# A change to a kernel

A Trainium2 kernel in raw Bass. Each change is traced through the code before it is run; then its result is given, and at the end why.

## The inputs

From the reference program:

~~~python
D_MODEL = 1024
BATCH = 1
SEQ = 1024
DEPTH = 1
DEC_BATCH = 8
DEC_SEQ = 1
PAST_LEN = 2048
PAGE_SIZE = 128
HEAD_DIM = 64
DIL_GROUPS = ((128, 1), (512, 4), (2048, 16))
N_GROUPS = 3
HEADS_PER_GROUP = 4
N_DIL_HEADS = N_GROUPS * HEADS_PER_GROUP
DIL_WIDTH = N_DIL_HEADS * HEAD_DIM
DIL_OUT = HEADS_PER_GROUP * HEAD_DIM
BLOCK = 128
POOL_WINDOWS = (2, 4, 8, 16)
POOL_GROUP = 128
POOL_WIDTH = POOL_GROUP * len(POOL_WINDOWS)
POOL_STATE = max(POOL_WINDOWS) - 1
MEM_LEN = 256
MEM_HEADS = 4
MEM_HEAD_DIM = 128
MEM_WIDTH = MEM_HEADS * MEM_HEAD_DIM
N_BUCKETS = 32
MAX_DISTANCE = 2048
D_FF = 2816
N_BRANCH = 3
IN_COLS = 3 * DIL_WIDTH + POOL_WIDTH + MEM_WIDTH + N_BRANCH * D_MODEL
EPS = 1e-6
NEG_INF = -1e30
kernel_name = "hybrid_dilated_pool_memory_decoder_step"
_drawn_inputs = setup_inputs
def setup_inputs(seed: int = 0) -> dict:
    key = jax.random.key(seed)
    ks = iter(jax.random.split(key, 40))
    f32 = jnp.float32
    def nrm(shape, scale):
        return jax.random.normal(next(ks), shape, f32) * scale
    def gain(shape):
        return 1.0 + nrm(shape, 0.1)
    D = D_MODEL
    inp = {}
    inp["x_prompt"] = nrm((BATCH, SEQ, D), 1.0)
    inp["x_sample"] = nrm((DEC_BATCH, DEC_SEQ, D), 1.0)
    for g, (win, dil) in enumerate(DIL_GROUPS):
        inp["cache_win%d_kv" % g] = nrm((DEPTH, DEC_BATCH, min(win, PAST_LEN), 2, HEADS_PER_GROUP, HEAD_DIM), 1.0)
    inp["state_pool"] = nrm((DEPTH, DEC_BATCH, POOL_STATE, POOL_WIDTH), 1.0)
    inp["cache_mem_kv"] = nrm((DEPTH, DEC_BATCH, MEM_LEN, 2, MEM_HEADS, MEM_HEAD_DIM), 1.0)
    inp["mem_prompt"] = nrm((BATCH, MEM_LEN, D), 1.0)
    inp["rel_bias"] = nrm((N_BUCKETS, N_DIL_HEADS), 0.5)
    inp["g_ffn1"] = gain((DEPTH, D))
    inp["w1_gate"] = nrm((DEPTH, D, D_FF), D ** -0.5)
    inp["w1_up"] = nrm((DEPTH, D, D_FF), D ** -0.5)
    inp["w1_down"] = nrm((DEPTH, D_FF, D), D_FF ** -0.5)
    inp["g_mix"] = gain((DEPTH, D))
    inp["w_in"] = nrm((DEPTH, D, IN_COLS), D ** -0.5)
    inp["w_pool"] = nrm((DEPTH, len(POOL_WINDOWS), POOL_GROUP, POOL_GROUP), POOL_GROUP ** -0.5)
    inp["pool_scale"] = gain((DEPTH, POOL_WIDTH))
    inp["g_mem"] = gain((DEPTH, D))
    inp["w_mem_kv"] = nrm((DEPTH, D, 2 * MEM_WIDTH), D ** -0.5)
    inp["w_oa"] = nrm((DEPTH, DIL_OUT, D), DIL_OUT ** -0.5)
    inp["w_ob"] = nrm((DEPTH, POOL_WIDTH, D), POOL_WIDTH ** -0.5)
    inp["w_oc"] = nrm((DEPTH, MEM_WIDTH, D), MEM_WIDTH ** -0.5)
    inp["w_out"] = nrm((DEPTH, D, D), D ** -0.5)
    inp["g_ffn2"] = gain((DEPTH, D))
    inp["w2_gate"] = nrm((DEPTH, D, D_FF), D ** -0.5)
    inp["w2_up"] = nrm((DEPTH, D, D_FF), D ** -0.5)
    inp["w2_down"] = nrm((DEPTH, D_FF, D), D_FF ** -0.5)
    inp["g_final"] = gain((D,))
    return inp
def setup_inputs(seed=0):
    import zlib
    import numpy as np
    out = dict(_drawn_inputs(seed))
    spreads = {}
    factors = {}
    for name, (base, spread) in spreads.items():
        noise = np.random.default_rng([zlib.crc32(name.encode()), seed]).standard_normal(out[name].shape)
        drawn = base * np.exp(spread * noise) if base else spread * noise
        out[name] = __import__('jax').numpy.asarray(drawn.astype(out[name].dtype))
    for name, factor in factors.items():
        out[name] = (out[name] * factor).astype(out[name].dtype)
    return out
~~~

## The kernel

This version passes the check below. Parts that the changes do not touch are left out, as marked.

~~~python
from contextlib import ExitStack
import numpy as np
import concourse.bass as bass
from concourse import mybir
F32 = mybir.dt.float32
F32R = mybir.dt.float32r
ALU = mybir.AluOpType
ACT = mybir.ActivationFunctionType
AX_X = mybir.AxisListType.X
P = 128
D = 1024
SEQ = 1024
NS = 8
T = SEQ + NS
KD = D // P
CHUNKS = ((0, 352), (352, 352), (704, 328))
NCH = len(CHUNKS)
CH = CHUNKS[0][1]
TB = SEQ // P
# ... lines 20 to 25 left out
    def __init__(self, eng, sem, base=0):
        self.eng, self.sem, self.base, self.n = eng, sem, base, 0
# ... lines 28 to 32 left out
def clear_semaphores(nc):
    nc.clear_and_free_semaphores(SEMS)
    SEMS.clear()
    nc.all_engine_barrier()
class Stage:
    def __init__(self, nc, name):
        self.nc, self.name, self.ctx = nc, name, ExitStack()
# ... lines 40 to 43 left out
    def sbuf(self, name, shape, dt=F32):
        return self.ctx.enter_context(self.nc.sbuf_tensor(f"{self.name}_{name}", shape, dt))
    def sem(self, name):
        sem = self.nc.alloc_semaphore(f"{self.name}_{name}")
        SEMS.append(sem)
        return sem
    def block(self):
        return self.ctx.enter_context(self.nc.Block())
def chunk(c):
    return slice(CHUNKS[c][0], CHUNKS[c][0] + CHUNKS[c][1])
def width(c):
    return slice(0, CHUNKS[c][1])
class Stream:
    def __init__(self, nc, ctx):
        self.raw = ctx.enter_context(nc.sbuf_tensor("stream_raw", [P, KD, 2 * P], F32))
        self.high, self.low = ([ctx.enter_context(nc.sbuf_tensor(f"stream_{part}{t}", [P, KD, P], F32R))
                                for t in range(2)] for part in ("high", "low"))
        self.arrived = nc.alloc_semaphore("stream_arrived")
        self.rounded = nc.alloc_semaphore("stream_rounded")
        self.split = nc.alloc_semaphore("stream_split")
        self.base = 0
    def load(self, sp, n, w, col, i=None):
# ... lines 66 to 82 left out
    def __init__(self, st, m, which):
        self.m, self.which = m, which
        self.high = st.sem("part_high")
        self.low = st.sem("part_low")
    def gain(self, k):
        return self.m.gain[:, self.which * KD + k:self.which * KD + k + 1]
    def scalar_high(self, act, k, c):
        act.activation(self.m.uh[:, k, chunk(c)], self.m.x[:, k, chunk(c)], ACT.Copy,
                       scale=self.gain(k)).then_inc(self.high, 1)
    def vector_low(self, dve, count, k, c):
        dve.wait_ge(self.high, count)
        dve.scalar_tensor_tensor(self.m.ul[:, k, chunk(c)], self.m.x[:, k, chunk(c)], self.gain(k),
                                 self.m.uh[:, k, chunk(c)].bitcast(F32), ALU.mult, ALU.subtract).then_inc(self.low, 1)
def load_tokens(nc, m, i, gains, first):
    with Stage(nc, "load") as st:
# ... lines 98 to 104 left out
        rows = st.sbuf("table", [NG * HG, NG, 384])
        parts = Parts(st, m, G_FFN1)
# ... lines 107 to 112 left out
        taken = st.sem("taken")
        ones_set = st.sem("ones_set")
        squared = st.sem("squared")
        shifted = st.sem("shifted")
        rooted = st.sem("rooted")
# ... lines 118 to 122 left out
        m.bias_stored = st.sem("stored")
        block = st.block()
# ... lines 125 to 182 left out
        def _(act):
            def square(s):
                b = order_b[s]
                act.wait_ge(tok_in[b], 16)
                if s >= 2:
                    act.wait_ge(squared, s - 1)
                act.activation(junk[0:size(b), s % 2, :], tok[0:size(b), b, :], ACT.Square,
                               accum_out=stat[0:size(b), 0, b:b + 1]).then_inc(squared, 1)
            def root(s):
                b = order_b[s]
# ... lines 193 to 199 stand in the diff
            for b in range(TB):
                square(b + 1)
                root(b)
                if b == 3:
# ... lines 204 to 211 stand in the diff
            act.wait_ge(spread, TB + 1)
# ... lines 213 to 216 left out
        def _(dve):
# ... lines 218 to 231 left out
            def low(c, half):
                for k in range(4 * half, 4 * half + 4):
                    parts.vector_low(dve, KD * c + k + 1, k, c)
# ... lines 235 to 242 left out
            for b in range(TB):
                diagonal(b)
                for half in range(2):
                    n = 2 * b + half
                    dve.wait_ge(turned, n + 1)
                    dve.tensor_copy(m.x[:, 4 * half:4 * half + 4, b * P:(b + 1) * P],
                                    m.ps[:, 1 + n % 4, :].rearrange("p (k t) -> p k t", k=4)).then_inc(taken, 1)
# ... lines 250 to 259 stand in the diff
            dve.wait_ge(ones_set, 2)
            dve.tensor_copy(rows[:, :, 127:127 + REACH + 1],
                            m.ps[0:NG * HG, 7, 0:NG * (REACH + 1)].rearrange("h (g r) -> h g r", g=NG)).then_inc(bias_taken, 1)
# ... lines 263 to 286 stand in the diff
class Norm:
    def __init__(self, st, m, which, banks):
        self.m, self.banks = m, banks
        self.parts = Parts(st, m, which)
        self.sq = st.sbuf("sq", [P, 2, CH])
        self.ssum = st.sbuf("ssum", [P, T])
        self.squared = st.sem("squared")
        self.summed = st.sem("summed")
# ... lines 295 to 309 stand in the diff
        if self.banks[c] in self.banks[:c]:
            pe.wait_ge(self.rooted, self.banks.index(self.banks[c]) + 1)
        pe.matmul(self.m.ps[:, self.banks[c], width(c)], self.m.mean[:, :], self.ssum[:, chunk(c)],
                  start=True, stop=True).then_inc(self.meaned, 1)
    def scalar_root(self, act, c):
        act.wait_ge(self.meaned, c + 1)
        act.activation(self.m.rstd[:, chunk(c)], self.m.ps[:, self.banks[c], width(c)], ACT.Sqrt,
                       bias=self.m.eps[:, :]).then_inc(self.rooted, 1)
    def vector_invert(self, dve, c):
        dve.wait_ge(self.rooted, c + 1)
        dve.reciprocal(self.m.rstd[:, chunk(c)], self.m.rstd[:, chunk(c)]).then_inc(self.inverted, 1)
# ... lines 321 to 323 left out
DOWN_UNITS = NCH * KD
# ... lines 325 to 328 left out
def ffn(nc, m, name, w_gate, w_up, w_down, rest, next_norm, then):
    with Stage(nc, name) as st:
# ... lines 331 to 336 left out
        hid_h = st.sbuf("hid_h", [P, 2, T], F32R)
# ... lines 338 to 344 stand in the diff
        up_split = st.sem("up_split")
# ... lines 346 to 354 left out
        block = st.block()
        stream, base = m.stream, m.stream.base
        wg = w_gate.rearrange("a (k p) f -> p (a k) f", p=P)
# ... lines 358 to 363 stand in the diff
                sp.dma_start(raw_up[:, :, :], wu[:, :, bass.ts(i, 2 * P)]).then_inc(up_in, 16)
# ... lines 365 to 377 left out
        def _(pe):
            def pair(i, last_pair):
                for n in range(GU_UNITS):
# ... lines 381 to 388 stand in the diff
# ... lines 389 to 412 left out
        def _(act):
# ... lines 414 to 436 left out
            if norm:
# ... lines 438 to 447 stand in the diff
# ... lines 448 to 452 left out
# ... lines 453 to 460 stand in the diff
                if more:
                    low_up(i + 1, t)
# ... lines 463 to 469 stand in the diff
# ... lines 470 to 486 left out
                for n in range(DOWN_UNITS):
                    c, o = divmod(n, KD)
                    dve.wait_ge(down_done, i * DOWN_UNITS + (n + 1))
                    dve.scalar_tensor_tensor(m.x[:, o, chunk(c)], m.ps[:, 4 + n % 4, width(c)], 0.5, m.x[:, o, chunk(c)],
                                             ALU.mult, ALU.add).then_inc(down_added, 1)
                    if n == KD - 1 and (more or not norm):
                        low(i, 1, more)
# ... lines 494 to 510 stand in the diff
# ... lines 511 to 516 left out
        squared = st.sem("squared")
        shifted = st.sem("shifted")
        rooted = st.sem("rooted")
# ... lines 520 to 522 left out
        block = st.block()
# ... lines 524 to 529 left out
        def _(pe):
            for b in range(BLOCKS):
                if b >= 4:
                    pe.wait_ge(normed, b - 3)
                for k in range(KD):
                    last = pe.transpose(m.ps[rows(b), 2 * (b % 4) + k // 4, (k % 4) * P:(k % 4 + 1) * P],
                                        m.x[:, k, b * P:min((b + 1) * P, T)], m.ident[:, :])
                last.then_inc(turned, 1)
        @block.scalar
        def _(act):
            def square(b):
                act.wait_ge(turned, b + 1)
                if b >= 2:
                    act.wait_ge(squared, b - 1)
                act.activation(junk[rows(b), b % 2, :], flat(b), ACT.Square,
                               accum_out=stat[rows(b), 0, b:b + 1]).then_inc(squared, 1)
            square(0)
            for b in range(BLOCKS):
                if b + 1 < BLOCKS:
                    square(b + 1)
                act.wait_ge(shifted, b + 1)
                act.activation(stat[rows(b), 1, b:b + 1], stat[rows(b), 1, b:b + 1], ACT.Sqrt).then_inc(rooted, 1)
# ... lines 552 to 568 left out
        def _(sp):
            sp.dma_start(gain[:, :], g_final.partition_broadcast(P)).then_inc(gain_in, 16)
            for b in range(TB):
                sp.wait_ge(normed, b + 1)
                sp.dma_start(yp[:, b, :], tok[:, b, :]).then_inc(out_done, 16)
            sp.wait_ge(normed, BLOCKS)
            sp.dma_start(y_sample.rearrange("n a d -> (n a) d"), tok[0:NS, TB, :]).then_inc(out_done, 16)
            sp.wait_ge(out_done, 16 * BLOCKS)
GROUPS = ((128, 1), (512, 4), (2048, 16))
NG = len(GROUPS)
HG = 4
DH = 64
# ... lines 581 to 584 left out
MH = 4
MEM = 256
# ... lines 587 to 592 left out
RES = GW + 2 * HG
class Product:
    def __init__(self, st, m, w, cols, pairs, then, banks=2 * NCH):
        self.banks = banks
        self.m, self.w, self.cols, self.pairs, self.then = m, w, cols, pairs, then
        self.base = m.stream.base
        self.done = st.sem("product_done")
# ... lines 600 to 611 stand in the diff
                    pe.wait_ge(ready, c * KD + (k + 1))
                last = product(pe, self.m.ps[:, n % self.banks, width(c)], stream.high[t][:, k, :], stream.low[t][:, k, :],
                               self.m.uh[:, k, chunk(c)], self.m.ul[:, k, chunk(c)], k == 0, k == KD - 1)
# ... lines 615 to 623 stand in the diff
    def scalar(self, act):
        with act.Fori(0, self.pairs) as i:
            for t in range(2):
                self.scalar_next(act, i, t)
    def vector_start(self, dve):
        dve.sem_inc(self.taken, self.banks)
    def vector_pair(self, dve, i, take, after=None):
        for n in range(2 * NCH):
            t, c = divmod(n, NCH)
            dve.wait_ge(self.done, i * (2 * NCH) + (n + 1))
            take(dve, i, t, c, self.m.ps[:, n % self.banks, width(c)]).then_inc(self.taken, 1)
            if c == NCH - 1:
# ... lines 636 to 643 stand in the diff
        for i in range(self.pairs):
            self.tensor_pair(pe, i, after=lambda n: beside(i * (2 * NCH) + n))
    def vector_beside(self, dve, take, beside):
        self.vector_start(dve)
        for i in range(self.pairs):
            self.vector_pair(dve, i, take, after=lambda n: beside(i * (2 * NCH) + n))
    def close(self):
        self.m.stream.base += self.pairs
# ... lines 652 to 656 left out
def attention(nc, m, g, w_in, new_kv, then, side_job=None, rest=None):
# ... lines 658 to 660 left out
    with Stage(nc, f"att{g}") as st:
        qkv = st.sbuf("qkv", [P, 6, T])
        with Stage(nc, f"qkv{g}") as pt:
# ... lines 664 to 678 left out
            def _(sp):
                proj.load(sp)
            @block.tensor
            def _(pe):
# ... lines 683 to 689 stand in the diff
                    rest.scalar(act)
                if side:
                    side.scalar(act, proj)
                else:
# ... lines 694 to 705 stand in the diff
                    side.gpsimd(gp)
# ... lines 707 to 710 left out
# ... lines 711 to 718 stand in the diff
# ... lines 719 to 729 left out
        stored = st.sem("stored")
        block = st.block()
# ... lines 732 to 737 stand in the diff
        def _(sp):
# ... lines 739 to 744 left out
            for b in range(TB):
                for part in range(max(1, P // length)):
# ... lines 747 to 749 left out
                    if t_first >= SEQ - kept or g == 2:
# ... lines 751 to 753 left out
                        dst = kv_out.rearrange("(l r) c -> r l c", r=dil)[r, l0 - (SEQ - kept) // dil:l0 - (SEQ - kept) // dil + rows, :]
                        sp.dma_start(dst, kv[part * rows:(part + 1) * rows, b, :]).then_inc(stored, 16)
            for b in range(TB):
                sp.wait_ge(res_taken, b + 1)
                for part in range(max(1, P // length)):
# ... lines 759 to 766 stand in the diff
# ... lines 767 to 816 left out
        def _(act):
            def exps(b):
# ... lines 819 to 822 left out
# ... lines 823 to 828 stand in the diff
# ... lines 829 to 835 left out
        def _(dve):
# ... lines 837 to 845 left out
            def soft(b):
# ... lines 847 to 851 left out
                dve.scalar_tensor_tensor(logit[:, b % 2, :, w], src[:, :, w], DH ** -0.5, bias[:, :, w], ALU.mult,
                                         ALU.add).then_inc(logits, 1)
                dve.wait_ge(logits, b + 1)
                dve.tensor_reduce(res[:, b, GW + HG:GW + 2 * HG], logit[:, b % 2, :, w], AX_X,
                                  ALU.max).then_inc(maxed, 1)
# ... lines 857 to 862 stand in the diff
# ... lines 863 to 883 left out
        self.kt = st.sbuf("kt", [P, MH, MEM])
# ... lines 885 to 890 left out
        self.squared = st.sem("squared")
        self.shifted = st.sem("shifted")
        self.rooted = st.sem("rooted")
# ... lines 894 to 898 left out
        self.taken = st.sem("taken")
        self.kt_done = st.sem("kt_done")
        self.kt_taken = st.sem("kt_taken")
        self.stored = st.sem("stored")
# ... lines 903 to 979 left out
def merge(nc, m, name, branch, first, w_in, w_o, bh, bl, kt, then, late, side_job=None):
# ... lines 981 to 998 left out
        block = st.block()
        units = 2 * NCH
        pairs = KD // 2
# ... lines 1002 to 1052 left out
            def high(i, t):
                if t == 0:
                    act.wait_ge(o_in, (i + 1) * 16)
                act.activation(o_h[t][:, :, :], raw_o[:, :, t * P:(t + 1) * P], ACT.Copy).then_inc(o_high, 1)
# ... lines 1057 to 1082 left out
            def low(i, t):
                dve.wait_ge(o_high, i * 2 + (t + 1))
                dve.tensor_tensor(o_l[t][:, :, :], raw_o[:, :, t * P:(t + 1) * P], o_h[t][:, :, :].bitcast(F32),
                                  ALU.subtract).then_inc(o_split, 1)
# ... lines 1087 to 1131 left out
            def _(gp):
                side.gpsimd(gp)
        stream.base += pairs
def mix_out(nc, m, w_out, next_norm, then):
    with Stage(nc, "mix_out") as st:
        pairs = KD // 2
        proj = Product(st, m, w_out, lambda i: i * (2 * P), pairs, then)
        norm = Norm(st, m, next_norm, (6, 7, 6))
        mix_high = st.sem("mix_high")
        mix_low = st.sem("mix_low")
        block = st.block()
        units = 2 * NCH
# ... lines 1144 to 1146 left out
        def _(sp):
            proj.load(sp)
        @block.tensor
        def _(pe):
            def mean(n):
                if n > NCH:
                    norm.tensor_mean(pe, n - NCH - 1, (pairs - 1) * units + n)
            proj.tensor_pair(pe, 0, ready=mix_low)
            with pe.Fori(1, pairs - 1) as i:
                proj.tensor_pair(pe, i)
            proj.tensor_pair(pe, pairs - 1, after=mean)
            norm.tensor_mean(pe, NCH - 1, pairs * units)
# ... lines 1159 to 1179 left out
        def _(dve):
            proj.vector_start(dve)
            for n in range(NCH * KD):
                c, k = divmod(n, KD)
# ... lines 1184 to 1208 stand in the diff
def pool_values(nc, m, z, w_in, then, caches, new_kv):
    rows = NS * HG
    with Stage(nc, "samp") as st:
        proj = Product(st, m, w_in, lambda i: i * (2 * P) + Z_COL, NPOOL // 2, then, banks=NCH)
# ... lines 1213 to 1227 left out
        stored = st.sem("stored")
# ... lines 1229 to 1245 left out
        block = st.block()
# ... lines 1247 to 1254 left out
        def _(sp):
# ... lines 1256 to 1261 left out
            for g in range(NG):
                dst = new_kv[g].rearrange("a n t c h e -> (a n t) c (h e)")
                for side in range(2):
                    sp.dma_start(dst[:, side, :], tok[:, (1 + side) * QKV + g * GW:(1 + side) * QKV + (g + 1) * GW]
                                 ).then_inc(stored, 16)
            sp.wait_ge(new_scored, 1)
            with nc.allow_non_contiguous_dma(reason="96 scores"):
                for g in range(NG):
                    sp.dma_start(m.new_scores[:, :, g], new_score[:, g, :]).then_inc(new_out, 16)
# ... lines 1271 to 1276 stand in the diff
                if u == 0:
# ... lines 1278 to 1281 left out
                if 1 <= u <= 4:
                    pe.wait_ge(tok_taken, 5)
                    for n in range(2 * (u - 1), 2 * u):
                        if n >= 2:
                            pe.wait_ge(multiplied, n - 1)
                        for g in range(NG):
# ... lines 1288 to 1307 stand in the diff
                            v = 2 * QKV + g * GW + c * P
                            pe.matmul(m.ps[:, 5 + c, 0:rows], tok[:, v:v + P], new_p[:, g, :], start=g == 0, stop=False,
# ... lines 1310 to 1319 left out
        def _(dve):
            order = Count(dve, own)
            def beside(u):
# ... lines 1323 to 1342 left out
                if u == 5:
# ... lines 1344 to 1351 left out
                    new = new_score[:, :, :].rearrange("n g h -> n (g h)")
# ... lines 1353 to 1366 stand in the diff
                    dve.wait_ge(normal, 1)
                    for g in range(NG):
# ... lines 1369 to 1375 stand in the diff
                    dve.tensor_copy(new_p[:, :, :], m.ps[0:NS, 4, 0:NG * rows].rearrange("p (g r) -> p g r", g=NG)
                                    ).then_inc(cols_taken, 1)
                if u == 11:
                    dve.wait_ge(weighed, 1)
                    for c in range(2):
                        for half in range(2):
                            part = slice(half * DH, (half + 1) * DH)
                            src = m.ps[part, 5 + c, 0:rows].rearrange("p (n h) -> p h n", h=HG)[:, 2 * c + half, :]
                            dve.tensor_copy(m.s_att[part, c, :], src)
            dve.memset(z[:, :, 0:PAD], 0.0).then_inc(cleared, 1)
            proj.vector_beside(dve, take, beside)
        @block.scalar
# ... lines 1388 to 1399 stand in the diff
        hist = st.sbuf("hist", [NS * HIST, POOL_W])
# ... lines 1401 to 1406 left out
        part = st.sbuf("part", [P, TB, NG, RES])
# ... lines 1408 to 1416 left out
        taken = st.sem("taken")
        own = st.sem("own")
        ready = st.sem("ready")
# ... lines 1420 to 1423 left out
        summed = st.sem("summed")
        att_turned = st.sem("att_turned")
        att_copied = st.sem("att_copied")
        stored = st.sem("stored")
        block = st.block()
# ... lines 1429 to 1434 left out
        def _(gp):
# ... lines 1436 to 1441 stand in the diff
            gp.dma_start(new_pool_sample.rearrange("a n r c -> (a n r) c"), zstok[:, :]).then_inc(stored, 16)
            for k in range(NPOOL):
                gp.wait_ge(copied, NCH * (k + 1))
                gp.dma_start(m.pool_out[:, k, :], z[:, k, PAD:PAD + SEQ]).then_inc(stored, 16)
            gp.wait_ge(att_copied, 4)
            gp.dma_start(m.att_out, attended).then_inc(stored, 16)
            gp.wait_ge(stored, 16 * (3 + NPOOL))
        @block.sync
        def _(sp):
            proj.load(sp)
        @block.tensor
        def _(pe):
            def map_group(k):
                pe.wait_ge(ready, k + 1)
                for c in range(NCH):
                    n = k * NCH + c
                    if n >= 5:
                        pe.wait_ge(copied, n - 4)
                    pe.matmul(map_bank(n), w[:, k, :], z[:, k, PAD + CHUNKS[c][0]:PAD + CHUNKS[c][0] + CHUNKS[c][1]],
                              start=True, stop=True).then_inc(mapped, 1)
            def beside(u):
                if u == 0:
# ... lines 1464 to 1467 left out
                    for k in range(NPOOL):
# ... lines 1469 to 1477 stand in the diff
# ... lines 1478 to 1484 left out
        def _(act):
            def copy_group(k):
                act.wait_ge(mapped, NCH * (k + 1))
# ... lines 1488 to 1499 stand in the diff
# ... lines 1500 to 1509 left out
        def _(dve):
# ... lines 1511 to 1528 left out
            def beside(u):
# ... lines 1530 to 1568 left out
                if u == 6:
                    order.then_wait(dve.tensor_tensor(whole, whole, part[:, :, 1, 0:GW], ALU.add))
                if u == 7:
# ... lines 1572 to 1584 stand in the diff
        stat = st.sbuf("stat", [P, 2, 4, MH])
# ... lines 1586 to 1595 left out
        stored = st.sem("stored")
# ... lines 1597 to 1603 stand in the diff
                sp.dma_start(m.mem_out[:, :, b * P:(b + 1) * P], q[:, :, b * P:(b + 1) * P]).then_inc(stored, 16)
            sp.wait_ge(stored, 16 * TB)
# ... lines 1606 to 1810 left out
def decoder_step(nc, i, o):
    SEMS.clear()
    m = Memory()
    with ExitStack() as ctx:
        def sb(name, shape, dt=F32):
            return ctx.enter_context(nc.sbuf_tensor(name, shape, dt))
# ... lines 1817 to 1837 left out
        m.mem_kt = nc.dram_tensor("mem_kt", (P, MH, MEM), F32).ap()
# ... lines 1839 to 1843 left out
        w_in = i["w_in"].rearrange("a (k p) f -> p (a k) f", p=P)
        w_out = i["w_out"].rearrange("a (k p) f -> p (a k) f", p=P)
        w_o = [i[n].rearrange("a (k p) f -> p (a k) f", p=P) for n in ("w_oa", "w_ob", "w_oc")]
        def gates(branch):
            return w_in, GATE_COL + branch * D
# ... lines 1849 to 1868 stand in the diff
                    (1, "b", NPOOL, gates(0), (m.pool_out, m.s_pool[:, :, :]), None),
                    (0, "a", 2, gates(2), (m.att_out, m.s_att[:, :, :]), lambda st: SampleMemory(st, m, i["cache_mem_kv"])),
# ... lines 1871 to 1886 left out
    for g, (_, dil) in enumerate(GROUPS):
# ... lines 1888 to 1916 left out
~~~

## The check

Each version is built for the chip and then run in the instruction-level simulator with its race detector on. The run must end, and the outputs must be finite and agree with the reference within bounds. A version can fail by a data race, a semaphore race, a deadlock, NaN or inf, wrong values, a read of memory that it has not written, or a refusal by the build. The simulator fills memory that was never written with NaN and refuses most reads of bytes that still belong to an earlier tile.

## Change 1, to the kernel above

~~~diff
--- before.py
+++ after.py
@@ -193,7 +193,7 @@
                 act.wait_ge(shifted, s + 1)
                 act.activation(stat[0:size(b), 1, b:b + 1], stat[0:size(b), 1, b:b + 1], ACT.Sqrt).then_inc(rooted, 1)
             def high(c, half):
-                act.wait_ge(taken, 2 * (3, 6)[c])
+                act.wait_ge(taken, 2 * 3)
                 for k in range(4 * half, 4 * half + 4):
                     parts.scalar_high(act, k, c)
             square(0)
@@ -204,8 +204,6 @@
                     act.wait_ge(small_taken, 2)
                 if b in (3, 4):
                     high(0, b - 3)
-                if b in (6, 7):
-                    high(1, b - 6)
             root(TB)
             for t in range(2):
                 m.stream.split_high(act, 0, t)
@@ -250,10 +248,7 @@
                 shift(b + 1)
                 if b in (4, 5):
                     low(0, b - 4)
-                if b == 7:
-                    low(1, 0)
             diagonal(TB)
-            low(1, 1)
             for t in range(2):
                 m.stream.split_low(dve, 0, t)
             dve.wait_ge(bias_made, 1)
@@ -263,24 +258,26 @@
             for g in range(NG):
                 dve.tensor_copy(m.cache_bias[:, g, :], m.ps[:, 7, 400 + 16 * g + HG * g:400 + 16 * g + HG * g + HG])
             dve.tensor_copy(m.new_bias[:, :], m.ps[0:NS, 7, 448:448 + NG * HG])
-    return Rest(parts)
+    return Rest(parts, 1)
 class Rest:
-    def __init__(self, parts=None, norm=None, roots=NCH):
-        self.parts, self.norm, self.roots = parts, norm, roots
-    def tensor(self, pe):
-        if self.parts:
-            pe.wait_ge(self.parts.low, NCH * KD)
+    def __init__(self, parts, parts_from, norm=None, roots_from=NCH):
+        self.parts, self.parts_from, self.norm, self.roots_from = parts, parts_from, norm, roots_from
+    def tensor(self, pe, c):
+        if c >= self.parts_from:
+            pe.wait_ge(self.parts.low, (c + 1) * KD)
+        if self.norm and c == NCH - 1:
+            pe.wait_ge(self.norm.rooted, NCH)
     def scalar(self, act):
-        if self.parts:
+        for c in range(self.parts_from, NCH):
             for k in range(KD):
-                self.parts.scalar_high(act, k, NCH - 1)
-        for c in range(self.roots, NCH):
+                self.parts.scalar_high(act, k, c)
+        for c in range(self.roots_from, NCH):
             self.norm.scalar_root(act, c)
     def vector(self, dve):
-        if self.parts:
+        for c in range(self.parts_from, NCH):
             for k in range(KD):
-                self.parts.vector_low(dve, KD * (NCH - 1) + k + 1, k, NCH - 1)
-        for c in range(self.roots, NCH):
+                self.parts.vector_low(dve, KD * c + k + 1, k, c)
+        for c in range(self.roots_from, NCH):
             self.norm.vector_invert(dve, c)
         if self.norm:
             dve.wait_ge(self.norm.inverted, NCH)
@@ -295,15 +292,15 @@
         self.meaned = st.sem("meaned")
         self.rooted = st.sem("rooted")
         self.inverted = st.sem("inverted")
-    def vector_clear(self, dve):
-        dve.memset(self.ssum[:, :], 0.0).then_inc(self.summed, 2)
+    def pool_clear(self, gp):
+        gp.memset(self.ssum[:, :], 0.0).then_inc(self.summed, 2)
     def scalar_square(self, act, count, parity, x, c):
         act.wait_ge(self.summed, count + 1)
         act.activation(self.sq[:, parity, width(c)], x, ACT.Square).then_inc(self.squared, 1)
-    def vector_sum(self, dve, count, parity, c):
-        dve.wait_ge(self.squared, count + 1)
-        dve.wait_ge(self.summed, count + 2)
-        dve.tensor_tensor(self.ssum[:, chunk(c)], self.ssum[:, chunk(c)], self.sq[:, parity, width(c)],
+    def add(self, engine, count, parity, c):
+        engine.wait_ge(self.squared, count + 1)
+        engine.wait_ge(self.summed, count + 2)
+        engine.tensor_tensor(self.ssum[:, chunk(c)], self.ssum[:, chunk(c)], self.sq[:, parity, width(c)],
                           ALU.add).then_inc(self.summed, 1)
     def tensor_mean(self, pe, c, count):
         pe.wait_ge(self.summed, count + 2)
@@ -338,7 +335,7 @@
         hid_l = st.sbuf("hid_l", [P, 2, T], F32R)
         silu = st.sbuf("silu", [P, 2, CH])
         up = st.sbuf("up", [P, CH])
-        norm = Norm(st, m, next_norm, (0, 2, 6)) if next_norm is not None else None
+        norm = Norm(st, m, next_norm, (0, 3, 6)) if next_norm is not None else None
         up_in = st.sem("up_in")
         d_in = st.sem("d_in")
         up_high = st.sem("up_high")
@@ -358,6 +355,7 @@
         wu = w_up.rearrange("a (k p) f -> p (a k) f", p=P)
         wd = w_down.rearrange("a (t p) d -> p (a t) d", p=P)
         LAST = PAIRS - 1
+        LATE = (NCH - 1) * KD
         @block.sync
         def _(sp):
             def load_up(i):
@@ -381,8 +379,7 @@
                     t, c = divmod(n, NCH)
                     if c == 0:
                         pe.wait_ge(stream.split, (base + i) * 2 + (t + 1))
-                    if c == NCH - 1:
-                        rest.tensor(pe)
+                    rest.tensor(pe, c)
                     pe.wait_ge(hid_done, i * GU_UNITS + (n + 1))
                     for side, w_h, w_l in ((0, stream.high[t], stream.low[t]), (1, up_h[t], up_l[t])):
                         if side == 1 and c == 0:
@@ -438,10 +435,11 @@
                 for n in range(DOWN_UNITS):
                     c, o = divmod(n, KD)
                     act.wait_ge(down_added, LAST * DOWN_UNITS + (n + 5))
-                    norm.parts.scalar_high(act, o, c)
                     norm.scalar_square(act, n, n % 2, m.x[:, o, chunk(c)], c)
-                    if c and o == 6:
-                        norm.scalar_root(act, c - 1)
+                    if n < LATE:
+                        norm.parts.scalar_high(act, o, c)
+                    if c == 1 and o == 6:
+                        norm.scalar_root(act, 0)
         @block.vector
         def _(dve):
             def low_up(i, t):
@@ -453,8 +451,6 @@
             low_up(0, 0)
             rest.vector(dve)
             low_up(0, 1)
-            if norm:
-                norm.vector_clear(dve)
             def low(i, t, more):
                 if more or then is not None:
                     stream.split_low(dve, base + i + 1, t)
@@ -463,7 +459,6 @@
             def norm_tile(n):
                 c, o = divmod(n, KD)
                 norm.parts.vector_low(dve, n + 1, o, c)
-                norm.vector_sum(dve, n, n % 2, c)
             def pair(i, more):
                 dve.wait_ge(d_high, i + 1)
                 dve.tensor_tensor(d_l[:, :, :], raw_d[:, :, :], d_h[:, :, :].bitcast(F32),
@@ -494,17 +489,25 @@
                     if not more and norm:
                         if n == 0:
                             low(i, 1, more)
-                        else:
+                        elif n <= LATE:
                             norm_tile(n - 1)
-                        if c and o == 7:
-                            norm.vector_invert(dve, c - 1)
+                        if n > LATE:
+                            norm.add(dve, n - 1, (n - 1) % 2, NCH - 1)
+                        if c == 1 and o == 7:
+                            norm.vector_invert(dve, 0)
             with dve.Fori(0, LAST) as i:
                 pair(i, True)
             pair(LAST, False)
             if norm:
-                norm_tile(DOWN_UNITS - 1)
+                norm.add(dve, DOWN_UNITS - 1, (DOWN_UNITS - 1) % 2, NCH - 1)
+        if norm:
+            @block.gpsimd
+            def _(gp):
+                norm.pool_clear(gp)
+                for n in range(LATE):
+                    norm.add(gp, n, n % 2, n // KD)
         stream.base += PAIRS
-    return Rest(norm=norm, roots=NCH - 1) if norm else None
+    return Rest(norm.parts, NCH - 1, norm, 1) if norm else None
 def final(nc, m, g_final, y_prompt, y_sample):
     BLOCKS = TB + 1
     with Stage(nc, "final") as st:
@@ -600,12 +603,14 @@
         self.taken = st.sem("product_taken")
     def load(self, sp):
         self.m.stream.load_all(sp, self.pairs, self.w, self.cols, self.then)
-    def tensor_pair(self, pe, i, ready=None, after=None):
+    def tensor_pair(self, pe, i, ready=None, after=None, rest=None):
         stream = self.m.stream
         for n in range(2 * NCH):
             t, c = divmod(n, NCH)
             if c == 0:
                 pe.wait_ge(stream.split, (self.base + i) * 2 + (t + 1))
+            if rest is not None:
+                rest.tensor(pe, c)
             pe.wait_ge(self.taken, i * (2 * NCH) + (n + 1))
             for k in range(KD):
                 if ready is not None and t == 0:
@@ -615,9 +620,9 @@
             last.then_inc(self.done, 1)
             if after is not None:
                 after(n)
-    def tensor(self, pe):
+    def tensor(self, pe, rest=None):
         with pe.Fori(0, self.pairs) as i:
-            self.tensor_pair(pe, i)
+            self.tensor_pair(pe, i, rest=rest)
     def scalar_next(self, act, i, t):
         act.wait_ge(self.done, i * (2 * NCH) + (t + 1) * NCH)
         self.m.stream.split_high(act, self.base + i + 1, t)
@@ -636,8 +641,10 @@
                 self.m.stream.split_low(dve, self.base + i + 1, t)
             if after is not None:
                 after(n)
-    def vector(self, dve, take):
+    def vector(self, dve, take, rest=None):
         self.vector_start(dve)
+        if rest is not None:
+            rest.vector(dve)
         with dve.Fori(0, self.pairs) as i:
             self.vector_pair(dve, i, take)
     def tensor_beside(self, pe, beside):
@@ -683,7 +690,7 @@
                 if side:
                     proj.tensor_beside(pe, lambda u: side.tensor(pe, u))
                 else:
-                    proj.tensor(pe)
+                    proj.tensor(pe, rest)
             @block.scalar
             def _(act):
                 if rest:
@@ -694,12 +701,10 @@
                     proj.scalar(act)
             @block.vector
             def _(dve):
-                if rest:
-                    rest.vector(dve)
                 if side:
                     proj.vector_beside(dve, take, lambda u: side.vector(dve, u))
                 else:
-                    proj.vector(dve, take)
+                    proj.vector(dve, take, rest)
             if side:
                 @block.gpsimd
                 def _(gp):
@@ -711,8 +716,8 @@
         falling = logit[:, 1, :, :]
         prob = st.sbuf("prob", [P, 2, HG, 2 * P])
         turned = st.sbuf("turned", [P, 2, 2, HG, P])
+        neg = st.sbuf("neg", [P, 2, HG])
         res = st.sbuf("res", [P, TB, RES])
-        neg = st.sbuf("neg", [P, 2, HG])
         bias_in = st.sem("bias_in")
         bias_ready = st.sem("bias_ready")
         kv_turned = st.sem("kv_turned")
@@ -732,6 +737,7 @@
         head_at = [2 * (i % 2) + i // 2 for i in range(HG)]
         def seen(b):
             return slice(0 if blocks[b][1] else P, 2 * P)
+        res_before = 16 * m.res_out
         kv_out = new_kv.rearrange("a n t c h d -> (a n t) (c h d)")
         kept = kv_out.shape[0]
         @block.sync
@@ -759,8 +765,8 @@
                     rows = min(P, length)
                     r, l0 = divmod(b * P + part * rows, length)
                     dst = m.group_out.rearrange("(l r) g c -> r l g c", r=dil)[r, l0:l0 + rows, g, :]
-                    n_out += 1
-                    sp.dma_start(dst, res[part * rows:(part + 1) * rows, b, :]).then_inc(stored, 16)
+                    m.res_out += 1
+                    sp.dma_start(dst, res[part * rows:(part + 1) * rows, b, :]).then_inc(m.res_stored, 16)
             sp.wait_ge(stored, 16 * n_out)
         @block.tensor
         def _(pe):
@@ -823,6 +829,8 @@
                 for i in range(HG):
                     act.activation(prob[:, b % 2, i, w], logit[:, b % 2, i, w], ACT.Exp, bias=neg[:, b % 2, i:i + 1],
                                    accum_out=res[:, b, GW + i:GW + i + 1]).then_inc(exped, 1)
+            if g:
+                act.wait_ge(m.res_stored, res_before)
             exps(0)
             for b in range(TB):
                 if b + 1 < TB:
@@ -857,6 +865,8 @@
                 dve.wait_ge(maxed, b + 1)
                 dve.tensor_scalar(neg[:, b % 2, :], res[:, b, GW + HG:GW + 2 * HG], -1.0, None,
                                   ALU.mult).then_inc(negated, 1)
+            if g:
+                dve.wait_ge(m.res_stored, res_before)
             soft(0)
             for b in range(TB):
                 if b + 1 < TB:
@@ -1184,25 +1194,28 @@
                 dve.wait_ge(mix_high, n + 1)
                 dve.tensor_tensor(m.ul[:, k, chunk(c)], m.mix[:, k, chunk(c)], m.uh[:, k, chunk(c)].bitcast(F32),
                                   ALU.subtract).then_inc(mix_low, 1)
-            norm.vector_clear(dve)
             def add(dve, i, t, c, src):
                 x = tile_of_x(i, t, c)
                 return dve.tensor_tensor(x, x, src, ALU.add)
             def pair(i, last):
                 def norm_tile(n):
                     t, c = divmod(n, NCH)
-                    norm.vector_sum(dve, i * units + n, n % 2, c)
                     if last and t == 1 and c < NCH - 1:
                         for k in range(KD):
                             norm.parts.vector_low(dve, KD * c + k + 1, k, c)
-                        if c:
-                            norm.vector_invert(dve, c - 1)
                 proj.vector_pair(dve, i, add, norm_tile)
             with dve.Fori(0, pairs - 1) as i:
                 pair(i, False)
             pair(pairs - 1, True)
+            norm.vector_invert(dve, 0)
+        @block.gpsimd
+        def _(gp):
+            norm.pool_clear(gp)
+            with gp.Fori(0, pairs) as i:
+                for n in range(units):
+                    norm.add(gp, i * units + n, n % 2, n % NCH)
         proj.close()
-    return Rest(norm.parts, norm, 1)
+    return Rest(norm.parts, NCH - 1, norm, 1)
 POOL_WINDOWS = (2, 4, 8, 16)
 HIST = 15
 PAD = 16
@@ -1271,6 +1284,7 @@
                 sp.wait_ge(new_out, 16 * NG)
                 sp.dma_start(prob[:, :, REACH], m.new_scores.rearrange("n h g -> (n h) g")).then_inc(new_back, 16)
             sp.wait_ge(stored, 16 * 2 * NG)
+            sp.wait_ge(m.res_stored, 16 * m.res_out)
         @block.tensor
         def _(pe):
             def beside(u):
@@ -1288,20 +1302,20 @@
                             last = pe.matmul(spread_queries(n, g), m.ident[0:NS, n:n + 1].to_broadcast([NS, P]),
                                              tok[:, g * GW:(g + 1) * GW], start=True, stop=True)
                         last.then_inc(spread, 1)
-                if u == 6:
+                if u == 7:
                     pe.wait_ge(logits, 1)
                     for g in range(NG):
                         last = pe.transpose(m.ps[0:rows, 7, g * P:(g + 1) * P],
                                             score[:, g, :, :].rearrange("p n h -> p (n h)"), m.ident[:, :])
                     last.then_inc(rowed, 1)
-                if u == 9:
+                if u == 10:
                     pe.wait_ge(normal, 2)
                     pe.wait_ge(own_of_in, 16)
                     for g in range(NG):
                         pe.transpose(m.ps[:, 3, g * rows:(g + 1) * rows], prob[:, g, 0:REACH], m.ident[0:rows, 0:rows])
                     pe.matmul(m.ps[0:NS, 4, 0:NG * rows], own_of[:, :], diag[:, :, :].rearrange("p g r -> p (g r)"),
                               start=True, stop=True).then_inc(coled, 1)
-                if u == 10:
+                if u == 11:
                     pe.wait_ge(cols_taken, 2)
                     for c in range(2):
                         for g in range(NG):
@@ -1353,14 +1367,14 @@
                     order.then_wait(dve.tensor_reduce(new, new_prod.rearrange("n (s d) -> n s d", d=DH), AX_X, ALU.add))
                     dve.scalar_tensor_tensor(new, new, DH ** -0.5, m.new_bias[:, :], ALU.mult,
                                              ALU.add).then_inc(new_scored, 1)
-                if u == 7:
+                if u == 8:
                     dve.wait_ge(rowed, 1)
                     order.then_wait(dve.tensor_copy(prob[:, :, 0:REACH],
                                                     m.ps[0:rows, 7, 0:NG * P].rearrange("p (g r) -> p g r", g=NG)))
                     dve.wait_ge(new_back, 16)
                     order.then_wait(dve.tensor_reduce(small[:, 0:1], flat, AX_X, ALU.max))
                     dve.tensor_scalar(small[:, 1:2], small[:, 0:1], -1.0, None, ALU.mult).then_inc(maxed, 1)
-                if u == 8:
+                if u == 9:
                     dve.wait_ge(exped, 1)
                     order.then_wait(dve.reciprocal(small[:, 3:4], small[:, 2:3]))
                     dve.tensor_scalar(flat, flat, small[:, 3:4], None, ALU.mult).then_inc(normal, 1)
@@ -1369,7 +1383,7 @@
                         ins = dve.tensor_scalar(diag[:, g, :], m.ident[0:rows, 0:rows], prob[:, g, REACH:REACH + 1],
                                                 None, ALU.mult)
                     ins.then_inc(normal, 1)
-                if u == 9:
+                if u == 10:
                     dve.wait_ge(coled, 1)
                     dve.tensor_copy(p_cols[:, :, :], m.ps[:, 3, 0:NG * rows].rearrange("p (g r) -> p g r", g=NG)
                                     ).then_inc(cols_taken, 1)
@@ -1388,12 +1402,13 @@
         def _(act):
             for t in range(2):
                 proj.scalar_next(act, 0, t)
+            proj.scalar_next(act, 1, 0)
             act.wait_ge(maxed, 1)
             act.activation(flat, flat, ACT.Exp, bias=small[:, 1:2], accum_out=small[:, 2:3]).then_inc(exped, 1)
-            for t in range(2):
-                proj.scalar_next(act, 1, t)
+            proj.scalar_next(act, 1, 1)
         proj.close()
-def memory_queries(nc, m, q, z, w_in, then, state_pool, w_pool, new_pool_prompt, new_pool_sample):
+def memory_queries(nc, m, q, z, w_in, then, kt, kt_in, state_pool, w_pool, new_pool_prompt,
+                   new_pool_sample):
     with Stage(nc, "qm") as st:
         proj = Product(st, m, w_in, lambda i: i * (2 * P) + QM_COL, MH // 2, then, banks=NCH)
         sums = st.sbuf("sums", [P, 2, PAD + SEQ])
@@ -1436,6 +1451,7 @@
             gp.dma_start(hist[:, :], state_pool.rearrange("a n r c -> (a n r) c")).then_inc(pool_in, 16)
             gp.dma_start(w[:, :, :], w_pool.rearrange("a g c d -> c (a g) d")).then_inc(pool_in, 16)
             gp.dma_start(inv[:, :, :], m.inv_in).then_inc(pool_in, 16)
+            gp.dma_start(kt[:, :, :], m.mem_kt).then_inc(kt_in, 16)
             gp.dma_start(part[:, :, :, :], m.group_out.rearrange("(b p) g c -> p b g c", p=P)).then_inc(part_in, 16)
             gp.wait_ge(taken, 2)
             gp.dma_start(new_pool_prompt.rearrange("a n r c -> (a n r) c"), ztok[:, :]).then_inc(stored, 16)
@@ -1469,9 +1485,9 @@
                         last = pe.transpose(m.ps[:, 5, k * NS * HIST:(k + 1) * NS * HIST], hist[:, k * P:(k + 1) * P],
                                             m.ident[0:NS * HIST, 0:NS * HIST])
                     last.then_inc(turned, 1)
-                if u in (1, 2, 4, 5):
-                    map_group((1, 2, 4, 5).index(u))
-                if u == 8:
+                if u in (2, 3, 5, 6):
+                    map_group((2, 3, 5, 6).index(u))
+                if u == 9:
                     pe.wait_ge(summed, 1)
                     pe.wait_ge(copied, NCH * NPOOL)
                     for n in range(4):
@@ -1488,12 +1504,12 @@
                 for c in range(NCH):
                     act.activation(z[:, k, PAD + CHUNKS[c][0]:PAD + CHUNKS[c][0] + CHUNKS[c][1]], map_bank(k * NCH + c),
                                    ACT.Copy, scale=m.gain[:, GAIN_ROWS + k:GAIN_ROWS + k + 1]).then_inc(copied, 1)
+            proj.scalar_next(act, 0, 0)
             copy_group(0)
-            proj.scalar_next(act, 0, 0)
             copy_group(1)
-            copy_group(2)
             act.wait_ge(shifted, NG)
             act.activation(fall[:, :, :, :], fall[:, :, :, :], ACT.Exp).then_inc(exped, 1)
+            copy_group(2)
             proj.scalar_next(act, 0, 1)
             copy_group(3)
             proj.scalar_next(act, 1, 0)
@@ -1572,13 +1588,11 @@
                     dve.tensor_tensor(whole, whole, part[:, :, 2, 0:GW], ALU.add).then_inc(summed, 1)
             proj.vector_beside(dve, take, beside)
         proj.close()
-def memory_attention(nc, m, q):
+def memory_attention(nc, m, q, kt, kt_in):
     MT = MEM // P
     scale = P ** -0.5
     with Stage(nc, "mematt") as st:
         v = st.sbuf("v", [P, MT, MEM_W])
-        kt = st.sbuf("kt", [P, MH, MEM])
-        kt_in = st.sem("kt_in")
         v_in = st.sem("v_in")
         prob = st.sbuf("prob", [P, 2, MH, MEM])
         turned_p = st.sbuf("turned_p", [P, 2, MT, MH, P])
@@ -1597,7 +1611,6 @@
         block = st.block()
         @block.sync
         def _(sp):
-            sp.dma_start(kt[:, :, :], m.mem_kt).then_inc(kt_in, 16)
             sp.dma_start(v[:, :, :], m.mem_v).then_inc(v_in, 16)
             for b in range(TB):
                 sp.wait_ge(res_taken, b + 1)
@@ -1849,20 +1862,23 @@
         w_gate1, w_gate2 = (i[n].rearrange("a (k p) f -> p (a k) f", p=P) for n in ("w1_gate", "w2_gate"))
         rest = load_tokens(nc, m, i, gains, (w_gate1, 0))
         rest = ffn(nc, m, "ffn1", i["w1_gate"], i["w1_up"], i["w1_down"], rest, G_MIX, (w_in, 0))
+        m.res_stored = nc.alloc_semaphore("res_stored")
+        m.res_out = 0
         for g in range(NG):
             keys = (lambda st: MemoryKeys(st, nc, m, i["mem_prompt"], i["w_mem_kv"], o["new_mem_kv_prompt"])) if g == 1 else None
             attention(nc, m, g, w_in, o[f"new_win{g}_kv_prompt"], (w_in, (g + 1) * GW if g + 1 < NG else Z_COL), keys,
                       rest if g == 0 else None)
-        clear_semaphores(nc)
         with Stage(nc, "queries") as queries:
             with nc.sbuf_tensor("z", [P, NPOOL, PAD + T], F32, side="right") as z:
                 pool_values(nc, m, z, w_in, (w_in, QM_COL), [i[f"cache_win{g}_kv"] for g in range(NG)],
                             [o[f"new_win{g}_kv_sample"] for g in range(NG)])
+                clear_semaphores(nc)
                 q = queries.sbuf("q", [P, MH, T])
-                memory_queries(nc, m, q, z, w_in, gates(1), i["state_pool"], i["w_pool"], o["new_pool_prompt"],
+                kt = queries.sbuf("kt", [P, MH, MEM])
+                kt_in = queries.sem("kt_in")
+                memory_queries(nc, m, q, z, w_in, gates(1), kt, kt_in, i["state_pool"], i["w_pool"], o["new_pool_prompt"],
                                o["new_pool_sample"])
-            memory_attention(nc, m, q)
-        clear_semaphores(nc)
+            memory_attention(nc, m, q, kt, kt_in)
         with nc.sbuf_tensor("mix", [P, KD, T], F32, side="right") as mix:
             m.mix = mix
             for branch, name, kt, then, late, job in (
~~~

### Trace

1. Hunks in order.
- `load_tokens`: `high`/`low` for chunk 1 leave; `Rest(parts, 1)` returned.
- `Rest`: per-chunk `tensor(pe, c)`; `parts_from`, `roots_from`.
- `Norm`: clear moves to Pool; `vector_sum` becomes `add(engine, ...)`; semaphore `summed`.
- `ffn`: norm banks (0,2,6) become (0,3,6); `LATE` = 16; Pool sums units 0..15, Vector 16..23; root 1 and chunk 2's parts go to the next stage.
- `Product`: `rest` passed into `tensor_pair` and `vector`.
- `attention`: `neg` allocated before `res`; `res` stores count on `m.res_stored`; waits on it for g > 0.
- `mix_out`: sums move to Pool; invert 0 moves after the pairs.
- `pool_values`: jobs shift one unit later; final wait on `m.res_stored`.
- `memory_queries`/`memory_attention`: `kt` loaded earlier; jobs shift.
- `decoder_step`: one clear moves after `pool_values`, one leaves.

2. Load to ffn1. Chunk 0 spans columns 0..351, so blocks 0..2, `taken` >= 6: `2 * 3` matches. High and low each reach 8 there; Rest adds chunks 1 and 2, with counts 9..24. PE waits `(c + 1) * KD`: 16 for c=1, 24 for c=2, none for c=0, whose parts are finished in load. The counts agree.

3. Pool sums in ffn. `pool_clear` gives `summed` 2. Add n waits `squared` n+1 and `summed` n+2. Trip 0 waits 2; trip 15 waits 17 and leaves 18. Vector's first add, at n=17, is `norm.add(dve, 16, 0, 2)`: waits 18, so Pool's increments are all before it. The last, 23, waits 25 and leaves 26. `scalar_square` n waits n+1, so slot n%2 is free after add n-2. Does any waiter see mixed increments? Each increment is behind its predecessor, so no. Both inputs and the output are SBUF fp32, which Pool can access.

4. Could Vector block at n=15? `norm_tile(14)` needs high 15, which Scalar gives after square 14; that needs `summed` 15, adds through 12, on Pool. Then invert 0 needs root 0, issued at n=14 by Scalar after `meaned` 1; the mean needs `summed` 10, adds 0..7. No step here depends on Vector going past 15. PE's placement of the means is left out.

5. Handover ffn1 to attention 0. High and low stop at 16; Rest supplies 17..24. Roots 1 and 2 read banks 3 and 6. Product uses `n % 6`: n=0,1,2 write banks 0..2; at n=2 (c=2) PE first waits `rooted` 3, so bank 3 at n=3 follows root 1's read. Bank 2 would have been written just after that wait too, while 3 is likewise covered. Vector ends Rest on `inverted` 3 before any take. This closes.

6. `mix_out`. Pool add i*6+n uses chunk n%3. Mean 0 runs after n=4 of the last pair with count 18+4, needing `summed` 24, which is 22 adds, through n=3 (t=1, c=0). Mean 2 shares bank 6 and waits `rooted` 1; the Scalar code is left out, but its handover `Rest(..., 1)` kept root 0 local before the change. Invert 0 after the pairs waits only on that root. Nothing circular appears.

7. `res` lifetime. Before, each `res` store incremented `stored` and `n_out`, and `sp.wait_ge(stored, 16 * n_out)` held the stage open. Now that wait covers the K/V stores only, and stage att{g} ends with `res` stores possibly in flight. `res_before` is taken before the loops add to `m.res_out`, so attention 1 waits for all of attention 0's stores before `exps`/`soft` write `res`. Same-address reuse by the next `res` is closed. Do other tiles land on those bytes earlier?

8. After attention 2 comes `pool_values`. The only added wait is `sp.wait_ge(m.res_stored, 16 * m.res_out)` at the end of SP's stream. It orders `group_out` before `memory_queries` reads it into `part`. It does not order Vector's first write, `dve.memset(z[:, :, 0:PAD], 0.0)`, or the later z writes. z is on `side="right"`, so its address matters.

9. Bytes per partition. z is 4 * (16 + 1032) * 4 = 16,768. With the usable space of about 208 KiB that the Trainium skill's SBUF page gives, z starts at about 196,100 if nothing else sits on the right.
Persistent left tiles: x, uh, ul at 33,024 each = 99,072; Stream 8,192 + 4 * 4,096 = 24,576; rstd 4,128; ident and mean 1,024. Sum 128,800, without small tiles.
Attention adds qkv 24,768; kv [P, 8, 512] 16,384; bias [P, 4, 256] 4,096; logit, prob, turned 8,192 each = 24,576; neg 32. Sum 69,856. So `res` starts near 198,656 and, at 8 * 264 * 4 = 8,448, ends near 207,104. Both ends lie inside about 196,100..212,800. Several declarations are left out, so these inferred sizes carry some doubt.

10. Sanity of the capacity: ffn needs about 128,800 + 76,832 = 205,632 with raw_up, up parts, raw_d, d parts, hid, silu, up, sq, ssum. It fits about 212,800 and shows the layout is that tight. With z's rows 4,192 apart, rows 1 and 2 begin near 200,416 and 204,608: pads inside `res`.

11. Does anything else order the last `res` stores before the memset? SP issues them after `res_taken`, then waits only on K/V stores. The Trainium skill's DMA page says completion is not FIFO per issuing engine and the ordering available is the completion semaphore. A barrier at a block's end joins engines; no printed line makes it wait for DMA. The stream loads that Vector knows complete by then were issued before these stores. So Vector may overwrite `res` bytes that a store is still reading.

12. Attention 1 with MemoryKeys writes tiles from about 153,600 up; `res` is 45 KiB above, and MemoryKeys' sizes are left out, so no claim there.

13. Remaining places. `pool_values`: chains at u = 7, 8, 9, 10, 11 keep order; Scalar's exp now follows `scalar_next(1, 0)`, which needs products 6..8, before Vector at u=9 needs `exped`. It closes. `kt` is waited for through `kt_in`, allocated after the clear. `copy_group(2)` now follows the `fall` exponent; PE's map for it is at u=5, and Vector's `shifted` jobs are left out.

14. Ranking. Semaphore counts and bank handovers close. The open place is `res`, whose store lost its stage-end wait while z, at the right end, is written at once. The forecast is a data race between the `res` store's read and the writes of z, conditional on the inferred layout.

Verdict before the run: it fails with a data race (chance of passing: 40 in 100).

### Result

The version failed with a data race.

~~~text
RaceCondition: Single-core race (core 0)
WRITE(z) without proper synchronization with prior op READ(att2_res) that updates res_stored to 272, but this WRITE only waited on res_stored >= 256. The prior op is SDMA packets on HWDGE queue of SP (qSPDynamicHW) engines 0,1,2,3,4,5,6,7,8,9,10,11,12,13,14,15 (#111 on engine 0).
Prior Instruction I-4575 :  SP DMACopy wait:S[att2_res_taken]>=1 out=[dt.float32@group_out_set+528:[[12672, 64], [1, 264]]] in=[dt.float32@att2_res_set:[[2112, 64], [1, 264]]] queue=qSPDynamicHW mode=Copy oob_is_err=True cce_op=AluOpType.bypass single_packet=False ant_dge_precooked=False  update:S[res_stored]+=16
Current Instruction I-5446 : DVE Memset out=[dt.float32@z_set:[[4192, 128], [1048, 4], [1, 16]]] mode=Const constant=0  update:S[samp_cleared]++1
~~~

## Trying a fix

Step 11 found it: `dve.memset(z[:, :, 0:PAD], 0.0)` (I-5446) may overwrite `att2_res` under SP's store I-4575. Its wait of 256 covers attentions 0 and 1; this store reaches 272, the total is 512. Vector, the only printed writer of `z`, needs `16 * m.res_out` first.

~~~diff
--- before.py
+++ after.py
@@ -1397,4 +1397,5 @@
                             src = m.ps[part, 5 + c, 0:rows].rearrange("p (n h) -> p h n", h=HG)[:, 2 * c + half, :]
                             dve.tensor_copy(m.s_att[part, c, :], src)
+            dve.wait_ge(m.res_stored, 16 * m.res_out)
             dve.memset(z[:, :, 0:PAD], 0.0).then_inc(cleared, 1)
             proj.vector_beside(dve, take, beside)
~~~

When `pool_values` is built, `m.res_out` is 8 + 8 + 16 = 32, so Vector waits for 512, every `res` increment. The stores were issued in earlier stages and need nothing from Vector here, so no cycle arises. By step 9 `res` likely lies wholly above the start of `z`, out of reach of the left tiles; a left-out DMA below it remains a risk. Later stages, with the moved clear and the shifted jobs, have not run yet and may hide a second fault. Chance of passing: 77 in 100.

The patched version passed the check.

The run confirms that one wait on Vector closes the race; the patched version was not run on a chip. The patch cures the fault. `vector_beside` calls `vector_start` after the new wait, so the PE's first banks wait for the stores too, an overlap given up. "the only printed writer of `z`" holds only inside `pool_values`: Scalar's `copy_group` writes it in `memory_queries`. That `res` lies wholly above the start of `z` is a guess from step 9's inferred layout.

## Why change 1 failed

The deciding rule is in the Trainium skill's DMA page: only the full completion count shows that a transfer is done. In the earlier kernel `sp.wait_ge(stored, 16 * n_out)` also counted the `res` stores and held the stage open until they had landed. A chip is open to the same harm: a store could carry overwritten bytes to `group_out`. Not run on hardware.

The trace in hindsight. The forecast was right. Steps 7, 8 and 11 decided it: the lost stage-end wait, the memset as first writer, and SP's wait too late for Vector.

The overlap in steps 9 and 10 rested on left-out declarations (`kv`, `bias` and `logit` among them). The result settles that `z` and `res` conflict, but not those addresses. The message names block 0 of `res`, which the trace's layout puts at 198,656..199,712; no pad starts there, the nearest being 200,416. So the true start of `res` or of `z` differs, as that of `res` would with the small tiles counted in, or the checker compares wider ranges.

Step 12 is false in "45 KiB above": 198,656 - 153,600 = 45,056 bytes, 44 KiB. The trace never formed 256, 272 or 512. The patched version passed with the moved clear and the shifted jobs in place, but no run tested those hunks alone.

To carry over. When a change moves DMA stores out of a stage's closing wait onto a longer-lived semaphore, check that the first writes to the freed bytes are ordered after the full count, by the writing engine's own wait or by another engine's wait that it is ordered behind. This includes writes to tiles allocated from the other end of SBUF.
